# A change to a kernel

A Trainium2 kernel in raw Bass. Each change is traced through the code before it is run; then its result is given, and at the end why.

## The inputs

From the reference program:

~~~python
D_MODEL = 1024
BATCH = 1
SEQ = 512
DEPTH = 1
N_MIXERS = 2
POOL_EXPAND = 2
D_POOL = POOL_EXPAND * D_MODEL
POOL_WINDOWS = (2, 4, 8, 16)
N_POOL_GROUPS = len(POOL_WINDOWS)
POOL_GROUP = D_POOL // N_POOL_GROUPS
HEAD_DIM = 64
N_HEADS = D_MODEL // HEAD_DIM
N_KV = 4
HPG = N_HEADS // N_KV
D_ATT = N_HEADS * HEAD_DIM
D_KV = N_KV * HEAD_DIM
N_BRANCH = 3
CMP_BLOCK = 32
CMP_STRIDE = 16
CMP_HIDDEN = 4 * HEAD_DIM
SEL_BLOCK = 64
SEL_TOPN = 8
WINDOW = 256
Q_BLOCK = 64
NSA_SPLITS = (D_ATT, D_KV, D_KV, D_KV, D_KV, D_KV, D_KV, D_ATT, N_BRANCH * N_HEADS)
NSA_VALUE_SLOTS = (2, 4, 6)
D_NSA_IN = sum(NSA_SPLITS)
N_POOL_LAYERS = (DEPTH + N_MIXERS - 1) // N_MIXERS
N_NSA_LAYERS = DEPTH // N_MIXERS
DN_ALPHA = (2.0 * DEPTH) ** 0.25
DN_BETA = (8.0 * DEPTH) ** -0.25
LN_EPS = 1e-5
NEG_INF = -1e30
FORCE_SCORE = 1e9
CHUNK = 64
MIX_WIDTH = D_MODEL
CONV_W = MIX_WIDTH // 2
LRU_W = MIX_WIDTH - CONV_W
N_CONV_HEADS = 8
N_LRU_HEADS = 8
CONV_HD = CONV_W // N_CONV_HEADS
def setup_inputs(seed=0):
    out = dict(first_inputs(seed))
    for name, value in second_inputs(seed + 1).items():
        if name != "x":
            out[name + "_2"] = value
    return out
def setup_inputs(seed=0):
    import zlib
    import numpy as np
    out = dict(_drawn_inputs(seed))
    spreads = {}
    factors = {'pool_scale': 8.0,
     'norm1_g_2': 5.534,
     'conv_b_b_2': 3.409,
     'b_r_2': 21.672,
     'b_i_2': 8.0,
     'gn_a_2': 52.439,
     'gn_b_2': 59.463,
     'norm2_g_2': 25.721,
     'final_g_2': 25.55}
    for name, (base, spread) in spreads.items():
        noise = np.random.default_rng([zlib.crc32(name.encode()), seed]).standard_normal(out[name].shape)
        drawn = base * np.exp(spread * noise) if base else spread * noise
        out[name] = __import__('jax').numpy.asarray(drawn.astype(out[name].dtype))
    for name, factor in factors.items():
        out[name] = (out[name] * factor).astype(out[name].dtype)
    return out
~~~

## The kernel

This version passes the check below. Parts that the changes do not touch are left out, as marked.

~~~python
import concourse.bass as bass
from concourse import mybir
from contextlib import ExitStack
P = 128
T = 512
NT = T // P
DM = 1024
KD = DM // P
WINDOWS = (2, 4, 8, 16)
NG = len(WINDOWS)
GC = 4
PAD = 16
NKP = NG * GC
ADA_W = 512
ADA_K = KD // 2
PAIRS = (2, 3, 3, 2)
PAIR0 = (0, 2, 5, 8, 10)
NPAIR = 12
ADA_RING = 2
ADA_ACC = 3
W_OUT2_ORDER = (0, 1, 2, 4, 5, 6, 7, 3)
FIRST_LATER = 6
FETCH = 128
DVE_SLOT, ACT_SLOT = 13, 104
WSLOTS = 4
NIN = NG * 8
NWO = 16
NRES = 6
NSEQ = NIN + NWO - NRES
FIRST2 = NIN + NWO
NJ = 4
XR, GR, GCT, XA, GB = range(5)
HEADS = 8
TOPK = 16
NKEYS = 128
DKH = 64
RING = 8
PLACES = (32, 40, 48, 108, 116, 124, 132, 148)
LATER = 4
STEPS = NT * HEADS
SLOTS = HEADS * TOPK
LN_EPS = 1e-5
EPS = 1e-6
ALPHA = 2.0 ** 0.25
LOWEST = -3.0e38
C_C, C_SCALE = 0, 8
C_CONVA, C_CONVB = 24, 36
C_CBB, C_BR, C_BI, C_LAM, C_GNA, C_GNB, NPAR = 52, 56, 60, 64, 68, 72, 76
def mixers_and_peer(nc, x, xT, par, ln_g, ln_b, w_in, w_grp, w_out, w_ada, b_ada, norm1, w_in2,
                    w_r, w_i, w_out2, norm2, w_q, keysT, experts, final_g, out):
    f32, u32, f32r = mybir.dt.float32, mybir.dt.uint32, mybir.dt.float32r
    ALU, ACT, AX = mybir.AluOpType, mybir.ActivationFunctionType, mybir.AxisListType
    with ExitStack() as ctx:
        def sb(name, shape, dt=f32):
            return ctx.enter_context(nc.sbuf_tensor(name, shape, dt))
        def sem(name):
            return ctx.enter_context(nc.semaphore(name))
        XRES = (nc.sbuf_base + 31) // 32 * 32
        xres = sb("xres", [P, NT, DM])
        ada = sb("ada", [P, 6, DM])
        LNW = (nc.sbuf_base + 31) // 32 * 32
        lnw = sb("lnw", [P, 2, DM])
        ident = sb("ident", [P, P])
# ... lines 64 to 68 left out
        stats = sb("stats", [P, 17])
# ... lines 70 to 72 left out
        KB = 256
        ARENA = (nc.sbuf_base + 31) // 32 * 32
        arena = sb("arena", [P, 156 * KB])
        def view(kb, n):
            at = int(kb * KB)
            return arena[:, at:at + n]
        def parts(name, kb, slots, n):
            t = nc.alloc_sbuf_tensor_at(name, [P, slots, 2, n], f32r, offset=ARENA + int(kb * 1024))
            return t
# ... lines 82 to 114 left out
        wq = view(0, KD * DM).rearrange("p (k f) -> p k f", k=KD)
        outb = view(76, DM)
        diag = view(56, RING * P).rearrange("p (r f) -> p r f", r=RING)
        h2 = view(92, NT * DM).rearrange("p (t f) -> p t f", t=NT)
        cur = lnw[:, 1, 0:2 * NKEYS].rearrange("p (c n) -> p c n", c=2)
        cand = lnw[:, 1, 256:512].rearrange("p (a b) -> p a b", a=TOPK)
        gate, dots, acts = (lnw[:, 1, 512 + 32 * i:544 + 32 * i].rearrange("p (e n) -> p e n", e=2) for i in range(3))
        idxf = lnw[:, 1, 608:624]
        keys = view(144, HEADS * NKEYS).rearrange("p (h n) -> p h n", h=HEADS)
        h2T = lnw[:, 0, :].rearrange("p (k f) -> p k f", k=KD)
        qT = ada[:, 0, 0:2 * P].rearrange("p (a t) -> p a t", a=2)
        hot = ada[:, 0, 256:768].rearrange("p (k c a) -> p k c a", k=TOPK, c=2)
        rest = ada[:, 0, 768:1024]
# ... lines 128 to 130 left out
        def slot(n):
            return view(PLACES[n % RING], 2 * DM)
        def hl_of(n):
            if NSEQ <= n < FIRST2:
                i = n - NSEQ
                return wres_hl[:, i, :, :] if i < 4 else wres2_hl[:, i - 4, :, :]
            r = n % WSLOTS
            if r < WSLOTS - 1:
                return w_hl[:, r, :, :]
            return w_hl_lnw[:, :, :] if n < NSEQ else w_hl_top[:, :, :]
        def raw_of(n):
            if NSEQ <= n < FIRST2:
                i = n - NSEQ
                return view((76 + 8 * i if i < 4 else 60 + 8 * (i - 4)) + 4, DM)
            r = n % WSLOTS
            if r < WSLOTS - 1:
                return view(32 + 8 * r + 4, DM)
            return lnw[:, 1, :] if n < NSEQ else view(152, DM)
        def raw_arrival(n):
            if n < NSEQ:
                return raw_arr[n % WSLOTS], 16 * (n // WSLOTS + 1)
            if n < FIRST2:
                return res_arr[n - NSEQ], 16
            return raw2_arr[n % WSLOTS], 16 * ((n - FIRST2) // WSLOTS + 1)
        def mm_count(n):
            return n + 1 if n < NSEQ else n + 1 - NRES
        def ada_bank(p):
            if p >= PAIR0[NG]:
                return ps[6 + p - PAIR0[NG]]
            g = max(g for g in range(NG) if PAIR0[g] <= p)
            return ps[4 + p - PAIR0[g]]
        topv = sb("topv", [P, 2, TOPK])
        topi = sb("topi", [P, 2, TOPK], u32)
        topf = sb("topf", [P, 2, TOPK])
        best = sb("best", [P, TOPK])
        bpos = sb("bpos", [P, TOPK], u32)
        ab = sb("ab", [P, TOPK, 2], u32)
        abf = sb("abf", [P, TOPK, 2])
        iota16 = sb("iota16", [P, TOPK])
        top1 = sb("top1", [P, 1])
        esum = sb("esum", [P, 1])
        tanhs = sb("tanhs", [P, 2, TOPK])
        idx = sb("idx", [P, 2, TOPK], u32)
        ps = [ctx.enter_context(nc.psum_tensor(f"ps{i}", [P, T], f32)) for i in range(8)]
# ... lines 175 to 213 left out
        rn_ready = sem("rn_ready")
        h2n_ready = sem("h2n_ready")
        y2_mm, y2_read, h2_ready, h2_tr, h2T_ready = map(
            sem, ("y2_mm", "y2_read", "h2_ready", "h2_tr", "h2T_ready"))
        q_mm, q_copied, score_mm, score_ready = map(sem, ("q_mm", "q_copied", "score_mm", "score_ready"))
        arr = [sem(f"arr{r}") for r in range(RING)]
        slot_free = sem("slot_free")
        pool_go = sem("pool_go")
        vec_go = sem("vec_go")
        best_ready, half_tanh, idx_ready = map(sem, ("best_ready", "half_tanh", "idx_ready"))
        dots_done, gelu_done, diag_ready = map(sem, ("dots_done", "gelu_done", "diag_ready"))
        tile_mm, tile_read = sem("tile_mm"), sem("tile_read")
        out_ready, out_stored, outb_free = sem("out_ready"), sem("out_stored"), sem("outb_free")
        COLUMNS = {None: slice(0, T), 0: slice(0, P), 1: slice(P, T)}
        def root_of(n):
            return rn if n % 2 == 0 else den
        def score_out(h, c):
            return ps[6 + c][:, h % 2 * NKEYS:(h % 2 + 1) * NKEYS]
        block = ctx.enter_context(nc.Block())
        def row_on_all(row):
            return row.rearrange("(a n) -> a n", a=1).to_broadcast([P, DM])
        @block.sync
        def _(sp):
            def load_chunk(n):
                if n < NSEQ:
                    if n >= WSLOTS:
                        sp.wait_ge(w_mm, n - WSLOTS + 1)
                elif n >= FIRST2 + WSLOTS:
                    sp.wait_ge(w_mm, mm_count(n - WSLOTS))
                if n < NIN:
                    src = w_in[n // 8, n % 8, :, :]
                elif n < FIRST2:
                    src = w_out[n - NIN, :, :]
                else:
                    src = w_in2[(n - FIRST2) // 5, (n - FIRST2) % 5, :, :]
                sp.dma_start(raw_of(n), src).then_inc(raw_arrival(n)[0], 16)
            for k in range(0, KD, 2):
                sp.dma_start(xT_s[:, k:k + 2, :], xT[k * P:(k + 2) * P, :].rearrange("(k p) t -> p k t", p=P)).then_inc(xT_in[k // 2], 16)
                if k == 0:
                    load_chunk(0)
                    sp.dma_start(pars[:, :], par).then_inc(par_in, 16)
            for n in range(1, NIN + 6):
                load_chunk(n)
            sp.wait_ge(yin_ready, NKP)
            for n in range(NSEQ, NSEQ + 4):
                load_chunk(n)
            load_chunk(NIN + 6)
            sp.wait_ge(grp_mm, NKP)
            for t in range(NT):
                sp.dma_start(xres[:, t, :], x[t * P:(t + 1) * P, :]).then_inc(x_in, 16)
            for n in range(NIN + 7, NSEQ):
                load_chunk(n)
            sp.wait_ge(ada_acc, 2 * NPAIR)
            for n in range(NSEQ + 4, FIRST2):
                load_chunk(n)
            sp.wait_ge(w_mm, 40)
            sp.dma_start(lnw[:, 0, :], row_on_all(ln_g)).then_inc(ln_in, 16)
            sp.dma_start(lnw[:, 1, :], row_on_all(ln_b)).then_inc(ln_in, 16)
            sp.wait_ge(w_mm, NSEQ)
            for n in range(FIRST2, FIRST2 + WSLOTS - 1):
                load_chunk(n)
            sp.wait_ge(yout_mm, NT)
            load_chunk(FIRST2 + WSLOTS - 1)
            sp.wait_ge(bd_zero, 2)
            for e in range(2):
                r = slice(64 * e, 64 * e + 64)
                sp.dma_start(bdr[r, :, r], w_r[e, :, :, :]).then_inc(bd_in, 16)
                sp.dma_start(bdi[r, :, r], w_i[e, :, :, :]).then_inc(bd_in, 16)
            sp.dma_start(keys.rearrange("p h n -> p (h n)"), keysT).then_inc(keys_in, 16)
            for n in range(FIRST2 + WSLOTS, FIRST2 + 5 * NJ):
                load_chunk(n)
                if n == FIRST2 + 6:
                    sp.wait_ge(h1_tr, NT)
                    sp.dma_start(wout2.rearrange("p k f -> p (k f)"), w_out2).then_inc(wout2_in, 16)
            sp.wait_ge(w_mm, mm_count(FIRST2 + 5 * NJ - 1))
            sp.dma_start(wq.rearrange("p k f -> p (k f)"), w_q).then_inc(wq_in, 16)
            sp.wait_ge(h2_ready, NT)
            sp.dma_start(fing, row_on_all(final_g)).then_inc(fing_in, 16)
            with sp.Fori(0, NT, 1) as t:
                for half in range(2):
                    sp.wait_ge(out_ready, 2 * t + half + 1)
                    c = slice(half * T, (half + 1) * T)
                    sp.dma_start(out[bass.ds(t * P, P), c], outb[:, c]).then_inc(out_stored, 16)
                sp.wait_ge(out_stored, 32 * t + 32)
                sp.sem_inc(outb_free, 1)
        @block.gpsimd
        def _(pool):
            nc.gpsimd.memset(ident[:, :], 0.0).then_inc(consts, 1)
            nc.gpsimd.memset(ones[:, :], 1.0).then_inc(consts, 1)
            nc.gpsimd.iota(iota16[:, :], pattern=[[1, TOPK]], base=0, channel_multiplier=0,
                           allow_small_or_imprecise_dtypes=True).then_inc(consts, 1)
            nc.gpsimd.iota(invcnt[:, :], pattern=[[1, PAD]], base=1, channel_multiplier=0,
                           allow_small_or_imprecise_dtypes=True).then_inc(consts, 1)
            pool.wait_ge(consts, 4)
            nc.gpsimd.affine_select(out=ident[:, :], in_=ident[:, :], compare_op=ALU.not_equal, fill=1.0,
                                    base=0, pattern=[[-1, P]], channel_multiplier=1).then_inc(consts, 1)
            def load_ada(b):
                if b >= ADA_RING:
                    pool.wait_ge(ada_acc, b - ADA_RING + 1)
                pool.dma_start(adaring[:, b % ADA_RING, :, :].rearrange("p k f -> p (k f)"),
                               w_ada[b, :, :]).then_inc(ada_arr[b % ADA_RING], 16)
            def load_grp(g):
                if g:
                    pool.wait_ge(grp_mm, GC * g)
                pool.dma_start(wgrp.rearrange("p c d -> p (c d)"), w_grp[g, :, :]).then_inc(grp_arr, 16)
            pool.wait_ge(x_hi, KD)
            load_ada(0)
            load_ada(1)
            load_grp(0)
            for n in range(6):
                pool.dma_start(ada[:, n, :], row_on_all(b_ada[n * DM:(n + 1) * DM])).then_inc(bada_in, 16)
            pool.dma_start(ntmp, row_on_all(norm1)).then_inc(ntmp_in, 16)
            for b in range(ADA_RING, 2 * NPAIR):
                load_ada(b)
# ... lines 328 to 330 left out
                if b == 2 * PAIR0[2] + 3:
                    pool.wait_ge(ada_added, 4)
                    pool.dma_start(ntmp, row_on_all(norm2)).then_inc(ntmp_in, 16)
            pool.wait_ge(yout_mm, NT)
            nc.gpsimd.memset(bdr, 0.0).then_inc(bd_zero, 1)
            nc.gpsimd.memset(bdi, 0.0).then_inc(bd_zero, 1)
            pool.wait_ge(w_mm, mm_count(FIRST2 + 5 * NJ - 1))
            with pool.Fori(0, STEPS // 2, 1) as i:
                for e in range(2):
                    pool.wait_ge(idx_ready, 2 * i + e + 1)
                    pool.sem_inc(pool_go, 1)
                    for n in range(TOPK):
                        pool.wait_ge(slot_free, 2 * TOPK * i + TOPK * e + n + 1)
                        pool.sem_inc(pool_go, 1)
                        nc.gpsimd.indirect_dma_start(
                            slot(n), None, experts,
                            bass.IndirectOffsetOnAxis(ap=idx[:, e, n:n + 1], axis=0)).then_inc(arr[n % RING], 16)
        @block.tensor
        def _(pe):
            mm = nc.tensor.matmul
            def split_mm(dst, lhs, rhs, first, final):
                mm(dst, lhsT=lhs[0], rhs=rhs[0], start=first, stop=False)
                mm(dst, lhsT=lhs[0], rhs=rhs[1], start=False, stop=False)
                return mm(dst, lhsT=lhs[1], rhs=rhs[0], start=False, stop=final)
            def chunk_mm(dst, w, x_hl, x_ready=None, halves=None):
                for k in range(KD):
                    if x_ready is not None:
                        pe.wait_ge(x_ready, k + 1)
                    if halves is not None and k % (KD // 2) == 0:
                        pe.wait_ge(halves, 2 * NT - 1 + k // (KD // 2))
                    c = slice(k * P, (k + 1) * P)
                    last = split_mm(dst[:, :], (w[:, 0, c], w[:, 1, c]), (x_hl[:, k, 0, :], x_hl[:, k, 1, :]),
                                    k == 0, k == KD - 1)
                last.then_inc(w_mm, 1)
            pe.wait_ge(consts, 5)
            pe.wait_ge(vconsts, 1)
            def sum_ada(p):
                pe.wait_ge(ada_acc, 2 * p + 2)
                mm(ada_bank(p)[:, :], lhsT=ones[:, :], rhs=adaacc[:, p % ADA_ACC, :], start=True,
                   stop=True).then_inc(acc_mm, 1)
            def sum_pairs(g):
                for i in range(PAIRS[g]):
                    pe.wait_ge(z_ready, GC * g + i + 1)
                    sum_ada(PAIR0[g] + i)
# ... lines 375 to 394 left out
            def wout_mm(c, t, first, final):
                bank = ps[4 * (c // 8) + t]
                w = hl_of(NIN + c)
                for i in range(2):
                    k, f = 2 * (c % 8) + i, slice(i * T, (i + 1) * T)
                    tok = slice(t * P, (t + 1) * P)
                    last = split_mm(bank[:, :], (yin_hi[:, k, tok], yin_lo[:, k, tok]), (w[:, 0, f], w[:, 1, f]),
                                    first and i == 0, final and i == 1)
                return last
# ... lines 404 to 419 left out
            def transpose_h1(t):
                pe.wait_ge(h1_ready, t + 1)
                for k in range(KD):
                    bank = ps[t] if k < 4 else ps[4 + t]
                    last = nc.tensor.transpose(bank[:, (k % 4) * P:(k % 4 + 1) * P],
                                               h1tmp[:, t % 2, k * P:(k + 1) * P], ident[:, :])
                last.then_inc(h1_tr, 1)
# ... lines 427 to 436 left out
            def head_means(n):
                pe.wait_ge(sq_ready, n + 1)
                if n >= 2:
                    pe.wait_ge(rn_ready, n - 1)
                if n % 2:
                    pe.wait_ge(sig_ready, n + 1)
                mm(ps[7 - n % 2][:, :], lhsT=headmean[:, :], rhs=(sqb if n % 2 == 0 else sqa)[:, 0:T],
                   start=True, stop=True).then_inc(norm_mm, 1)
            read_by = {XR: xr_copied, GR: gg_ready, GCT: gc_copied, XA: v_ready, GB: ya_ready}
            for j in range(NJ):
                for s in range(5):
# ... lines 448 to 455 left out
                    if s == GR:
# ... lines 457 to 461 left out
                        mm(ps[6][:, :], lhsT=bdi[:, j, :], rhs=cx[:, 0:T], start=True, stop=True).then_inc(gates_mm, 1)
            def wout2_mm(t, half, n):
                bank = ps[(0, 2, 4, 4)[t] + half]
                k = W_OUT2_ORDER[n]
                last = mm(bank[:, :], lhsT=yT[:, t, k, :], rhs=wout2[:, k, half * T:(half + 1) * T],
                          start=n == 0, stop=n == KD - 1)
                if n == KD - 1:
                    last.then_inc(y2_mm, 1)
# ... lines 470 to 489 left out
            def transpose_h2(src, bank):
                for k in range(KD):
                    last = nc.tensor.transpose(ps[bank + k // 4][:, (k % 4) * P:(k % 4 + 1) * P],
                                               src[:, k * P:(k + 1) * P], ident[:, :])
                last.then_inc(h2_tr, 1)
            def query(h, bank):
                for k in range(KD):
                    last = mm(ps[bank][:, 0:P], lhsT=wq[:, k, (h % HEADS) * P:(h % HEADS + 1) * P],
                              rhs=h2T[:, k, :], start=(k == 0), stop=(k == KD - 1))
                last.then_inc(q_mm, 1)
            def score(h):
                for c in range(2):
                    r = slice(DKH * c, DKH * c + DKH)
                    last = mm(score_out(h, c), lhsT=qT[r, h % 2, :], rhs=keys[r, h % HEADS, :],
                              start=True, stop=True)
                last.then_inc(score_mm, 1)
            pe.wait_ge(h2_ready, 1)
            transpose_h2(h2[:, 0, :], 0)
            pe.wait_ge(v_ready, NJ)
            for n in range(2):
                wout2_mm(1, 1, n)
            pe.wait_ge(wq_in, 16)
            pe.wait_ge(keys_in, 16)
            pe.wait_ge(h2T_ready, 2)
            query(0, 0)
            wout2_mm(1, 1, 2)
            pe.wait_ge(q_copied, 1)
            pe.wait_ge(rn_ready, 2 * NJ + 2)
            score(0)
            for n in range(3, 6):
                wout2_mm(1, 1, n)
            pe.wait_ge(yT_ready, 2 * NJ + 2)
            for half in range(2):
                for n in range(6, 8):
                    wout2_mm(1, half, n)
            query(1, 1)
            pe.wait_ge(ya_ready, NJ)
            wout2_mm(2, 0, 0)
            pe.wait_ge(q_copied, 2)
            score(1)
            for half in range(2):
                for n in range(1 - half, 8):
                    wout2_mm(2, half, n)
            pe.wait_ge(y2_read, 2)
            pe.wait_ge(q_copied, 2)
            pe.sem_inc(tile_read, 2)
            def expert_step(t, e, later=False):
                h = e + 2
                for n in range(TOPK):
# ... lines 539 to 546 left out
                    if n == 1:
                        if h == HEADS:
                            pe.wait_ge(h2T_ready, 2 * t + 4)
                        query(h, 2 + h % 2)
                    if n == 5:
                        pe.wait_ge(q_copied, HEADS * t + h + 1)
                        pe.wait_ge(score_ready, 2 * HEADS * t + 2 * (h - 1))
                        score(h)
                    if n == 6 and h == HEADS - 1:
# ... lines 556 to 569 left out
        def _(act):
            def hi_part(n):
                act.wait_ge(*raw_arrival(n))
                nc.scalar.copy(hl_of(n)[:, 0, :], raw_of(n)).then_inc(hi_ready, 1)
# ... lines 574 to 582 left out
            def grp_hi_parts(g, *chunks):
                for c in chunks:
                    act.wait_ge(grp_arr, 16 * g + 16)
                    if g:
                        act.wait_ge(grp_mm, GC * g)
                    nc.scalar.copy(wgrp_hi[:, c, :], wgrp[:, c, :]).then_inc(grp_hi, 1)
                    act.wait_ge(m_ready, GC * g + c + 1)
                    nc.scalar.copy(pooled_hi[:, c, :], pooled[:, c, :]).then_inc(grp_hi, 1)
# ... lines 591 to 613 left out
            def yin_hi_part(c):
                act.wait_ge(yin_ready, c + 1)
                nc.scalar.copy(yin_hi[:, c, :], yin[:, c, :]).then_inc(yin_hi_ready, 1)
# ... lines 617 to 623 left out
            def root_of_squares(row, junk, nth):
                act.wait_ge(row_ready, nth)
                nc.scalar.activation(junk, row, ACT.Square, accum_out=stats[:, 14:15])
                act.drain()
                nc.scalar.activation(stats[:, 14:15], stats[:, 14:15], ACT.Sqrt, scale=1.0 / DM,
                                     bias=stats[:, 15:16]).then_inc(root_ready, 1)
            def h1_hi_part(t):
                act.wait_ge(h1_tr, t + 1)
                for b in range(2):
                    k, tok = slice(4 * b, 4 * b + 4), slice(t * P, (t + 1) * P)
                    nc.scalar.copy(h1T_hl[:, k, 0, tok],
                                   ps[4 * b + t][:, :].rearrange("p (k f) -> p k f", k=4)).then_inc(h1_hi, 1)
# ... lines 636 to 646 left out
            def head_root(n, part=None):
                c = COLUMNS[part]
                act.wait_ge(norm_mm, n + 1)
                if n >= 2:
                    act.wait_ge(yT_ready, n - 1)
                nc.scalar.activation(root_of(n)[:, c], ps[7 - n % 2][:, c], ACT.Sqrt,
                                     bias=stats[:, 15:16]).then_inc(rn_ready, 1)
            def next_hi(i):
                if i + 3 < 5 * NJ:
                    hi_part(FIRST2 + i + 3)
# ... lines 657 to 692 left out
            for part in range(2):
                head_root(2 * NJ - 2, part)
                head_root(2 * NJ - 1, part)
            def copy_h2T(nth, bank):
                act.wait_ge(h2_tr, nth)
                for b in range(2):
                    nc.scalar.copy(h2T[:, 4 * b:4 * b + 4, :],
                                   ps[bank + b][:, :].rearrange("p (k f) -> p k f", k=4)).then_inc(h2T_ready, 1)
            def copy_q(h, bank, nth):
                act.wait_ge(q_mm, nth)
                nc.scalar.copy(qT[:, h % 2, :], ps[bank][:, 0:P]).then_inc(q_copied, 1)
            def copy_score(h):
                act.wait_ge(score_mm, h + 1)
                for c in range(2):
                    nc.scalar.copy(cur[:, c, :], score_out(h, c)).then_inc(score_ready, 1)
            def square_half(row, half, nth):
                act.wait_ge(row_ready, nth)
                c = slice(half * T, (half + 1) * T)
                nc.scalar.activation(junk2[:, c], row[:, c], ACT.Square, accum_out=stats[:, 13 + half:14 + half])
                act.drain()
                if half == 0:
                    nc.scalar.activation(stats[:, 12:13], stats[:, 13:14], ACT.Identity, scale=1.0 / DM,
                                         bias=stats[:, 15:16])
            def root_of_halves():
                act.drain()
                nc.scalar.activation(stats[:, 14:15], stats[:, 14:15], ACT.Sqrt, scale=1.0 / DM,
                                     bias=stats[:, 12:13]).then_inc(root_ready, 1)
            for half in range(2):
                square_half(xres[:, 0, :], half, NT + 1 + half)
            root_of_halves()
            copy_h2T(1, 0)
            copy_q(0, 0, 1)
            copy_score(0)
            copy_q(1, 1, 2)
            act.wait_ge(best_ready, 1)
            nc.scalar.activation(best[:, :], best[:, :], ACT.Tanh, scale=0.5).then_inc(half_tanh, 1)
            act.wait_ge(idx_ready, 1)
            copy_score(1)
            root_of_squares(xres[:, 1, :], junk2, NT + 3)
            def act_step(step, parity, switch=None, row=None, late=None):
                for n in range(TOPK):
                    act.wait_ge(dots_done, step * TOPK + n + 1)
                    nc.scalar.activation(acts[:, parity, n:n + 1], dots[:, parity, n:n + 1], ACT.Gelu).then_inc(gelu_done, 1)
                    if row is not None and n in (1, 2):
                        square_half(outb, n - 1, row)
                    if n == 3:
                        act.wait_ge(best_ready, step + 2)
                        nc.scalar.activation(best[:, :], best[:, :], ACT.Tanh, scale=0.5).then_inc(half_tanh, 1)
                    if n == 4:
                        copy_q(parity, 2 + parity, step + 3)
                    if row is not None and n == 5:
                        root_of_halves()
                    if n == 7:
                        act.wait_ge(score_mm, step + 3)
                        for c in range(2):
                            nc.scalar.copy(cur[:, c, :], score_out(parity, c)).then_inc(score_ready, 1)
                    if n == 10 and switch is not None:
                        copy_h2T(switch + 2, 2)
                    if n == 2 and late is not None:
                        root_of_squares(xres[:, late, :], junk2, NT + 2 + late)
            for e in range(LATER):
                act_step(e, e % 2, late={1: 2, 3: 3}.get(e))
            with act.Fori(0, NT - 1, 1) as t:
                act.wait_ge(h2_tr, t + 1)
                nc.scalar.copy(h2next, h2[:, t + 1, :]).then_inc(h2n_ready, 1)
                for e in range(LATER, LATER + HEADS):
                    act_step(t * HEADS + e, e % 2, t if e == HEADS - 3 else None,
                             t + 2 * NT + 2 if e == HEADS + 1 else None)
            act.wait_ge(h2_tr, NT)
            nc.scalar.copy(h2next, h2[:, NT - 1, :]).then_inc(h2n_ready, 1)
            for e in range(LATER, HEADS):
                act_step((NT - 1) * HEADS + e, e % 2, NT - 1 if e == HEADS - 3 else None)
# ... lines 765 to 769 left out
        def _(dve):
# ... lines 771 to 783 left out
            def lo_part(n):
                dve.wait_ge(hi_ready, n + 1)
                tt(hl_of(n)[:, 1, :], raw_of(n), hl_of(n)[:, 0, :].bitcast(f32), ALU.subtract).then_inc(lo_ready, 1)
# ... lines 787 to 801 left out
            def lam_tail(part):
                if part == 0:
                    dve.wait_ge(lam_exp, 1)
                    ts(lscr[:, 0, :], lscr[:, 0, :], 1.0, None, ALU.add).then_inc(lam_one, 1)
                if part == 1:
                    dve.wait_ge(lam_ln, 1)
                    tt(lscr[:, 0, :], lscr[:, 0, :], lscr[:, 1, :], ALU.add)
                    dve.drain()
                    ts(lrate[:, 0, :], lscr[:, 0, :], -4.0, None, ALU.mult).then_inc(lrate_ready, 1)
                    ts(lrate[:, 1, :], lscr[:, 0, :], -8.0, None, ALU.mult).then_inc(lrate_ready, 1)
# ... lines 812 to 824 left out
            def ada_add(p):
                dve.wait_ge(acc_mm, p + 1)
                q, c = p // 2, slice(p % 2 * ADA_W, (p % 2 + 1) * ADA_W)
                dst = ada[:, q, c]
                dve.wait_ge(bada_in, 96)
                last = tt(dst, ada_bank(p)[:, :], dst, ALU.add)
                if q in (1, 4):
                    dve.wait_ge(ntmp_in, 16 if q == 1 else 32)
                    dve.drain()
                    last = stt(dst, dst, 1.0, ntmp[:, c], ALU.add, ALU.mult)
                last.then_inc(ada_added, 1)
# ... lines 836 to 853 left out
            def yin_lo_part(c):
                dve.wait_ge(yin_hi_ready, c + 1)
                tt(yin_lo[:, c, :], yin[:, c, :], yin_hi[:, c, :].bitcast(f32), ALU.subtract).then_inc(yin_lo_ready, 1)
            def split_grp(g, c):
                for n, (dst, src, hi) in enumerate(((wgrp_lo, wgrp, wgrp_hi), (pooled_lo, pooled, pooled_hi))):
                    dve.wait_ge(grp_hi, 2 * GC * g + 2 * c + n + 1)
                    last = tt(dst[:, c, :], src[:, c, :], hi[:, c, :].bitcast(f32), ALU.subtract)
                last.then_inc(grp_lo, 1)
            def gated(g, d):
                c = GC * g + d
                dve.wait_ge(grp_mm, c + 1)
                dve.wait_ge(z_ready, c + 1)
                stt(yin[:, c, :], ps[d][:, :], pars[:, C_SCALE + c:C_SCALE + c + 1], zs[:, d, :],
                    ALU.mult, ALU.mult).then_inc(yin_ready, 1)
# ... lines 868 to 921 left out
            def first_half(t):
                row = xres[:, t, 0:T]
                stt(row, row, ALPHA, ps[t][:, :], ALU.mult, ALU.add)
                dve.drain()
                nc.vector.bn_stats(lnst[:, t, 0:6], row)
# ... lines 927 to 934 left out
            def inverse_root(col, nth):
                dve.wait_ge(root_ready, nth)
                nc.vector.reciprocal(stats[:, col:col + 1], stats[:, col:col + 1])
                dve.drain()
            def h1_lo_part(t):
                for b in range(2):
                    dve.wait_ge(h1_hi, 2 * t + b + 1)
                    k, tok = slice(4 * b, 4 * b + 4), slice(t * P, (t + 1) * P)
                    tt(h1T_hl[:, k, 1, tok], ps[4 * b + t][:, :].rearrange("p (k f) -> p k f", k=4),
                       h1T_hl[:, k, 0, tok].bitcast(f32), ALU.subtract).then_inc(h1_lo, 1)
            dve.wait_ge(ln_in, 32)
            for t in range(NT):
# ... lines 947 to 956 left out
                inverse_root(13, 2 * t + 1)
                stt(row, row, stats[:, 13:14], lnw[:, 1, :], ALU.mult, ALU.add).then_inc(row_ready, 1)
                dve.drain()
                if t >= 2:
                    dve.wait_ge(h1_tr, t - 1)
                tt(h1, row, ada[:, 1, :], ALU.mult)
                inverse_root(14, 2 * t + 2)
                stt(h1, h1, stats[:, 14:15], ada[:, 0, :], ALU.mult, ALU.add).then_inc(h1_ready, 1)
                if t == 2:
                    h1_lo_part(0)
# ... lines 967 to 972 left out
            def par(col, j):
                return pars[:, col + j:col + j + 1]
            def head_norm(n, part=None):
                j, c = n // 2, COLUMNS[part]
                tiles = slice(c.start // P, c.stop // P)
                y, gn, k = (gg, C_GNB, NJ + j) if n % 2 == 0 else (ya, C_GNA, j)
                dve.wait_ge(rn_ready, n + 1 if part != 1 else n + 3)
                r = root_of(n)[:, c]
                nc.vector.reciprocal(r, r)
                dve.drain()
                stt(yT[:, tiles, k, :], y[:, c].rearrange("p (t f) -> p t f", f=P), par(gn, j),
                    r.rearrange("p (t f) -> p t f", f=P), ALU.mult, ALU.mult).then_inc(yT_ready, 1)
            def next_lo(i):
                if i < 5 * NJ:
                    lo_part(FIRST2 + i)
            def first_h2():
                row, hrow = xres[:, 0, :], h2[:, 0, :]
                for half in range(2):
                    c = slice(half * T, (half + 1) * T)
                    dve.wait_ge(y2_mm, half + 1)
                    last = tt(xtmp[:, c], ps[half][:, :], ada[:, 2, c], ALU.mult)
                    dve.drain()
                    tt(row[:, c], row[:, c], xtmp[:, c], ALU.add).then_inc(row_ready, 1)
                last.then_inc(y2_read, 1)
                dve.drain()
                tt(hrow, row, ada[:, 4, :], ALU.mult)
                inverse_root(14, 2 * NT + 1)
                stt(hrow, hrow, stats[:, 14:15], ada[:, 3, :], ALU.mult, ALU.add).then_inc(h2_ready, 1)
            for j in range(NJ):
                if j:
                    next_lo(5 * j + 2)
                dve.wait_ge(xr_copied, j + 1)
                w = C_CONVB + 4 * j
                c = cx[:, 0:T]
                ts(c, xrp[:, 0:T], pars[:, w:w + 1], par(C_CBB, j), ALU.mult, ALU.add)
                for k in range(1, 4):
                    dve.drain()
# ... lines 1010 to 1018 left out
                u, h, y = iu[:, 0:T], hh[:, 0:T], gg[:, 0:T]
                ts(o, o, 0.0, None, ALU.min).then_inc(om_ready, 1)
                tt(u, u, c, ALU.mult)
                dve.drain()
# ... lines 1023 to 1025 left out
                dve.wait_ge(gc_copied, j + 1)
                tt(vp[:, 2:2 + T], gcs[:, 0:T], ps[XA][:, :], ALU.mult).then_inc(v_ready, 1)
                dve.drain()
                w = C_CONVA + 3 * j
# ... lines 1030 to 1040 left out
                dve.wait_ge(gg_ready, j + 1)
                tt(y, y, h, ALU.mult).then_inc(yb_ready, 1)
                dve.wait_ge(w_mm, NSEQ + 5 * j + GB + 1)
                tt(ca, ca, ps[GB][:, :], ALU.mult).then_inc(ya_ready, 1)
            for part in range(2):
                head_norm(2 * NJ - 2, part)
                head_norm(2 * NJ - 1, part)
            first_h2()
            def h2_piece(t, piece):
# ... lines 1050 to 1056 left out
                if piece == 2:
                    dve.drain()
                    tt(row, row, xtmp, ALU.add).then_inc(row_ready, 1)
                if piece == 3:
                    dve.drain()
                    tt(hrow, row, ada[:, 4, :], ALU.mult)
                if piece == 4:
                    inverse_root(14, 2 * NT + t + 1)
                    stt(hrow, hrow, stats[:, 14:15], ada[:, 3, :], ALU.mult, ALU.add).then_inc(h2_ready, 1)
            cf = cand.rearrange("p a b -> p (a b)")
            def key_piece(c, piece):
                dve.drain()
                if piece == 0:
                    nc.vector.max(topv[:, c, 0:8], cur[:, c, :])
                    dve.drain()
                    nc.vector.max_index(topi[:, c, 0:8], topv[:, c, 0:8], cur[:, c, :])
                if piece == 1:
                    nc.vector.match_replace(rest[:, 0:NKEYS], topv[:, c, 0:8], cur[:, c, :], LOWEST)
                    dve.drain()
                    nc.vector.max(topv[:, c, 8:16], rest[:, 0:NKEYS])
                if piece == 2:
                    nc.vector.max_index(topi[:, c, 8:16], topv[:, c, 8:16], rest[:, 0:NKEYS])
                    dve.drain()
                    ts(topf[:, c, :], topi[:, c, :], float(NKEYS) if c == 0 else 1.0, None, ALU.mult)
            def pair_piece(piece):
                dve.drain()
                if piece == 0:
                    tt(cand, topv[:, 0, :].unsqueeze(2).to_broadcast([P, TOPK, TOPK]),
                       topv[:, 1:2, :].to_broadcast([P, TOPK, TOPK]), ALU.add)
                    dve.drain()
                    nc.vector.max(best[:, 0:8], cf)
                if piece == 1:
                    nc.vector.max_index(bpos[:, 0:8], best[:, 0:8], cf)
                if piece == 2:
                    nc.vector.match_replace(rest, best[:, 0:8], cf, LOWEST)
                    dve.drain()
                    nc.vector.max(best[:, 8:16], rest)
                if piece == 3:
                    nc.vector.max_index(bpos[:, 8:16], best[:, 8:16], rest)
                    nc.vector.tensor_copy(top1[:, :], best[:, 0:1])
                if piece == 4:
                    ts(best[:, :], best[:, :], top1[:, 0:1], None, ALU.subtract).then_inc(best_ready, 1)
                    ts(ab[:, :, 0], bpos[:, :], 4, None, ALU.logical_shift_right)
                    ts(ab[:, :, 1], bpos[:, :], TOPK - 1, None, ALU.bitwise_and)
                    dve.drain()
                    nc.vector.tensor_copy(abf[:, :, :], ab[:, :, :])
            def index_piece(piece, to):
                dve.drain()
                if piece == 0:
                    tt(hot, abf[:, :, :].unsqueeze(3).to_broadcast([P, TOPK, 2, TOPK]),
                       iota16[:, :].unsqueeze(1).unsqueeze(1).to_broadcast([P, TOPK, 2, TOPK]), ALU.is_equal)
                if piece == 1:
                    tt(hot, hot, topf[:, :, :].unsqueeze(1).to_broadcast([P, TOPK, 2, TOPK]), ALU.mult)
                if piece == 2:
                    nc.vector.tensor_reduce(idxf, hot.rearrange("p k c a -> p k (c a)"), AX.X, ALU.add)
                if piece == 3:
                    nc.vector.tensor_copy(idx[:, to, :], idxf).then_inc(idx_ready, 1)
            def gate_piece(piece, to):
                plus, minus = tanhs[:, 0, :], tanhs[:, 1, :]
                if piece == 0:
                    ts(plus, best[:, :], 1.0, None, ALU.add)
                    ts(minus, best[:, :], -1.0, 1.0, ALU.mult, ALU.add)
                    dve.drain()
                    nc.vector.reciprocal(minus, minus)
                if piece == 1:
                    dve.drain()
                    nc.vector.tensor_tensor_reduce(out=plus, in0=plus, in1=minus, scale=1.0, scalar=0.0, op0=ALU.mult,
                                                   op1=ALU.add, accum_out=esum[:, :])
                    dve.drain()
                    nc.vector.reciprocal(esum[:, :], esum[:, :])
                    dve.drain()
                    ts(gate[:, to, :], plus, esum[:, 0:1], None, ALU.mult)
            dve.wait_ge(score_ready, 2)
            for c in range(2):
                for piece in range(3):
                    key_piece(c, piece)
            for piece in range(5):
                pair_piece(piece)
            for piece in range(4):
                index_piece(piece, 0)
            dve.wait_ge(half_tanh, 1)
            gate_piece(0, 0)
            gate_piece(1, 0)
            dve.drain()
            for piece in range(5):
                h2_piece(1, piece)
            dve.wait_ge(score_ready, 4)
            for c in range(2):
                for piece in range(3):
# ... lines 1146 to 1149 left out
            def output(t, piece):
                c = slice(piece % 2 * T, (piece % 2 + 1) * T)
                if piece < 2:
# ... lines 1153 to 1156 left out
                    else:
                        dve.wait_ge(slot_free, (t + 1) * SLOTS + RING)
                    tt(outb[:, c], ps[piece][:, :], ada[:, 5, c], ALU.mult).then_inc(tile_read, 1)
                elif piece < 4:
                    dve.drain()
# ... lines 1162 to 1164 left out
                else:
                    if piece == 4:
                        dve.wait_ge(fing_in, 16)
                        inverse_root(14, t + 3 * NT + 1)
                    stt(outb[:, c], outb[:, c], stats[:, 14:15], fing[:, c], ALU.mult, ALU.mult).then_inc(out_ready, 1)
            beside = {(0, 0): (0, 1), (0, 8): (2, 3), (1, 8): (4, 5)}
            late_h2 = {(0, 1): (2, 0), (0, 4): (2, 1), (0, 10): (2, 2), (1, 0): (2, 3), (1, 8): (2, 4),
# ... lines 1172 to 1225 left out
_OUT = (1, T, DM)
def kernel(**inputs):
# ... lines 1228 to 1231 left out
    def channels(v):
        v = v.reshape(-1, v.shape[-1] // P, P)
        return v.transpose(2, 1, 0).reshape(P, -1)
    def k_major(w):
        return w.reshape(-1, P, w.shape[-1]).transpose(1, 0, 2).reshape(P, -1)
# ... lines 1237 to 1266 left out
    for name, v in arrays.items():
        v = np.ascontiguousarray(v)
        feeds[f"in_{name}"] = v
        args.append(nc.dram_tensor(f"in_{name}", v.shape, mybir.dt.from_np(v.dtype), kind="ExternalInput").ap())
    args.append(nc.dram_tensor("out_x", (T, DM), mybir.dt.float32, kind="ExternalOutput").ap())
# ... lines 1272 to 1275 left out
~~~

## The check

Each version is built for the chip and then run in the instruction-level simulator with its race detector on. The run must end, and the outputs must be finite and agree with the reference within bounds. A version can fail by a data race, a semaphore race, a deadlock, NaN or inf, wrong values, a read of memory that it has not written, or a refusal by the build. The simulator fills memory that was never written with NaN and refuses most reads of bytes that still belong to an earlier tile.

## Change 1, to the kernel above

~~~diff
--- before.py
+++ after.py
@@ -21,7 +21,7 @@
 W_OUT2_ORDER = (0, 1, 2, 4, 5, 6, 7, 3)
 FIRST_LATER = 6
 FETCH = 128
-DVE_SLOT, ACT_SLOT = 13, 104
+DVE_SLOT, ACT_SLOT = 127, 106
 WSLOTS = 4
 NIN = NG * 8
 NWO = 16
@@ -32,6 +32,7 @@
 XR, GR, GCT, XA, GB = range(5)
 HEADS = 8
 TOPK = 16
+EIGHT = 8
 NKEYS = 128
 DKH = 64
 RING = 8
@@ -220,6 +221,7 @@
         slot_free = sem("slot_free")
         pool_go = sem("pool_go")
         vec_go = sem("vec_go")
+        half_tr = sem("half_tr")
         best_ready, half_tanh, idx_ready = map(sem, ("best_ready", "half_tanh", "idx_ready"))
         dots_done, gelu_done, diag_ready = map(sem, ("dots_done", "gelu_done", "diag_ready"))
         tile_mm, tile_read = sem("tile_mm"), sem("tile_read")
@@ -287,7 +289,7 @@
                     sp.dma_start(wout2.rearrange("p k f -> p (k f)"), w_out2).then_inc(wout2_in, 16)
             sp.wait_ge(w_mm, mm_count(FIRST2 + 5 * NJ - 1))
             sp.dma_start(wq.rearrange("p k f -> p (k f)"), w_q).then_inc(wq_in, 16)
-            sp.wait_ge(h2_ready, NT)
+            sp.wait_ge(h2_ready, NT + 1)
             sp.dma_start(fing, row_on_all(final_g)).then_inc(fing_in, 16)
             with sp.Fori(0, NT, 1) as t:
                 for half in range(2):
@@ -337,9 +339,10 @@
             pool.wait_ge(w_mm, mm_count(FIRST2 + 5 * NJ - 1))
             with pool.Fori(0, STEPS // 2, 1) as i:
                 for e in range(2):
-                    pool.wait_ge(idx_ready, 2 * i + e + 1)
-                    pool.sem_inc(pool_go, 1)
                     for n in range(TOPK):
+                        if n % EIGHT == 0:
+                            pool.wait_ge(idx_ready, 4 * i + 2 * e + n // EIGHT + 1)
+                            pool.sem_inc(pool_go, 1)
                         pool.wait_ge(slot_free, 2 * TOPK * i + TOPK * e + n + 1)
                         pool.sem_inc(pool_go, 1)
                         nc.gpsimd.indirect_dma_start(
@@ -503,20 +506,26 @@
                     last = mm(score_out(h, c), lhsT=qT[r, h % 2, :], rhs=keys[r, h % HEADS, :],
                               start=True, stop=True)
                 last.then_inc(score_mm, 1)
-            pe.wait_ge(h2_ready, 1)
-            transpose_h2(h2[:, 0, :], 0)
+            for b in range(2):
+                pe.wait_ge(h2_ready, b + 1)
+                for k in range(4 * b, 4 * b + 4):
+                    last = nc.tensor.transpose(ps[b][:, (k % 4) * P:(k % 4 + 1) * P],
+                                               h2[:, 0, k * P:(k + 1) * P], ident[:, :])
+                last.then_inc(half_tr if b == 0 else h2_tr, 1)
             pe.wait_ge(v_ready, NJ)
-            for n in range(2):
-                wout2_mm(1, 1, n)
+            wout2_mm(1, 1, 0)
             pe.wait_ge(wq_in, 16)
             pe.wait_ge(keys_in, 16)
-            pe.wait_ge(h2T_ready, 2)
-            query(0, 0)
-            wout2_mm(1, 1, 2)
+            for k in range(KD):
+                if k % 4 == 0:
+                    pe.wait_ge(h2T_ready, k // 4 + 1)
+                last = mm(ps[0][:, 0:P], lhsT=wq[:, k, 0:P], rhs=h2T[:, k, :], start=(k == 0), stop=(k == KD - 1))
+            last.then_inc(q_mm, 1)
+            wout2_mm(1, 1, 1)
             pe.wait_ge(q_copied, 1)
             pe.wait_ge(rn_ready, 2 * NJ + 2)
             score(0)
-            for n in range(3, 6):
+            for n in range(2, 6):
                 wout2_mm(1, 1, n)
             pe.wait_ge(yT_ready, 2 * NJ + 2)
             for half in range(2):
@@ -720,13 +729,15 @@
             for half in range(2):
                 square_half(xres[:, 0, :], half, NT + 1 + half)
             root_of_halves()
-            copy_h2T(1, 0)
+            for b in range(2):
+                act.wait_ge(*((half_tr, 1), (h2_tr, 1))[b])
+                nc.scalar.copy(h2T[:, 4 * b:4 * b + 4, :],
+                               ps[b][:, :].rearrange("p (k f) -> p k f", k=4)).then_inc(h2T_ready, 1)
             copy_q(0, 0, 1)
-            copy_score(0)
             copy_q(1, 1, 2)
             act.wait_ge(best_ready, 1)
             nc.scalar.activation(best[:, :], best[:, :], ACT.Tanh, scale=0.5).then_inc(half_tanh, 1)
-            act.wait_ge(idx_ready, 1)
+            act.wait_ge(idx_ready, 2)
             copy_score(1)
             root_of_squares(xres[:, 1, :], junk2, NT + 3)
             def act_step(step, parity, switch=None, row=None, late=None):
@@ -997,7 +1008,9 @@
                 dve.drain()
                 tt(hrow, row, ada[:, 4, :], ALU.mult)
                 inverse_root(14, 2 * NT + 1)
-                stt(hrow, hrow, stats[:, 14:15], ada[:, 3, :], ALU.mult, ALU.add).then_inc(h2_ready, 1)
+                for half in range(2):
+                    c = slice(half * T, (half + 1) * T)
+                    stt(hrow[:, c], hrow[:, c], stats[:, 14:15], ada[:, 3, c], ALU.mult, ALU.add).then_inc(h2_ready, 1)
             for j in range(NJ):
                 if j:
                     next_lo(5 * j + 2)
@@ -1064,14 +1077,17 @@
                     inverse_root(14, 2 * NT + t + 1)
                     stt(hrow, hrow, stats[:, 14:15], ada[:, 3, :], ALU.mult, ALU.add).then_inc(h2_ready, 1)
             cf = cand.rearrange("p a b -> p (a b)")
-            def key_piece(c, piece):
+            def key_piece(c, piece, score=None):
+                row = cur[:, c, :] if score is None else score[c]
                 dve.drain()
                 if piece == 0:
-                    nc.vector.max(topv[:, c, 0:8], cur[:, c, :])
-                    dve.drain()
-                    nc.vector.max_index(topi[:, c, 0:8], topv[:, c, 0:8], cur[:, c, :])
+                    nc.vector.max(topv[:, c, 0:8], row)
+                    dve.drain()
+                    nc.vector.max_index(topi[:, c, 0:8], topv[:, c, 0:8], row)
                 if piece == 1:
-                    nc.vector.match_replace(rest[:, 0:NKEYS], topv[:, c, 0:8], cur[:, c, :], LOWEST)
+                    replaced = nc.vector.match_replace(rest[:, 0:NKEYS], topv[:, c, 0:8], row, LOWEST)
+                    if score is not None:
+                        replaced.then_inc(score_ready, 1)
                     dve.drain()
                     nc.vector.max(topv[:, c, 8:16], rest[:, 0:NKEYS])
                 if piece == 2:
@@ -1110,7 +1126,22 @@
                 if piece == 2:
                     nc.vector.tensor_reduce(idxf, hot.rearrange("p k c a -> p k (c a)"), AX.X, ALU.add)
                 if piece == 3:
-                    nc.vector.tensor_copy(idx[:, to, :], idxf).then_inc(idx_ready, 1)
+                    nc.vector.tensor_copy(idx[:, to, :], idxf).then_inc(idx_ready, 2)
+            def first_indices(half):
+                r = slice(EIGHT * half, EIGHT * half + EIGHT)
+                ts(ab[:, r, 0], bpos[:, r], 4, None, ALU.logical_shift_right)
+                ts(ab[:, r, 1], bpos[:, r], TOPK - 1, None, ALU.bitwise_and)
+                dve.drain()
+                nc.vector.tensor_copy(abf[:, r, :], ab[:, r, :])
+                dve.drain()
+                tt(hot[:, r], abf[:, r, :].unsqueeze(3).to_broadcast([P, EIGHT, 2, TOPK]),
+                   iota16[:, :].unsqueeze(1).unsqueeze(1).to_broadcast([P, EIGHT, 2, TOPK]), ALU.is_equal)
+                dve.drain()
+                tt(hot[:, r], hot[:, r], topf[:, :, :].unsqueeze(1).to_broadcast([P, EIGHT, 2, TOPK]), ALU.mult)
+                dve.drain()
+                nc.vector.tensor_reduce(idxf[:, r], hot[:, r].rearrange("p k c a -> p k (c a)"), AX.X, ALU.add)
+                dve.drain()
+                nc.vector.tensor_copy(idx[:, 0, r], idxf[:, r]).then_inc(idx_ready, 1)
             def gate_piece(piece, to):
                 plus, minus = tanhs[:, 0, :], tanhs[:, 1, :]
                 if piece == 0:
@@ -1126,14 +1157,19 @@
                     nc.vector.reciprocal(esum[:, :], esum[:, :])
                     dve.drain()
                     ts(gate[:, to, :], plus, esum[:, 0:1], None, ALU.mult)
-            dve.wait_ge(score_ready, 2)
+            dve.wait_ge(score_mm, 1)
             for c in range(2):
                 for piece in range(3):
-                    key_piece(c, piece)
-            for piece in range(5):
-                pair_piece(piece)
-            for piece in range(4):
-                index_piece(piece, 0)
+                    key_piece(c, piece, (score_out(0, 0), score_out(0, 1)))
+            pair_piece(0)
+            pair_piece(1)
+            dve.drain()
+            first_indices(0)
+            pair_piece(2)
+            pair_piece(3)
+            dve.drain()
+            ts(best[:, :], best[:, :], top1[:, 0:1], None, ALU.subtract).then_inc(best_ready, 1)
+            first_indices(1)
             dve.wait_ge(half_tanh, 1)
             gate_piece(0, 0)
             gate_piece(1, 0)
~~~

### Trace

1. Diff inventory.
- `DVE_SLOT, ACT_SLOT` become 127 and 106. Their uses are left out.
- `EIGHT = 8` and semaphore `half_tr` are new.
- SP waits for `h2_ready` at NT + 1 = 5.
- Pool waits on `idx_ready` twice per step, and increments `pool_go` one more time.
- PE transposes h2 tile 0 in two halves (ps[0], ps[1]), splits the waits of query(0), and shifts the `wout2_mm(1, 1, n)` calls.
- ACT copies h2T by halves, loses `copy_score(0)`, and waits for `idx_ready` 2.
- DVE writes h2 tile 0 in halves, and reads the first scores straight from ps[6] and ps[7]. `match_replace` increments `score_ready`. `index_piece` increments by 2, and `first_indices` is new.

2. Constants. `EIGHT` is used only in printed lines. The slot constants are used in left-out lines, so nothing is assumed from them. `half_tr` is created by `sem("half_tr")` before use. It has one increment, on the fourth transpose, and one wait for 1.

3. `h2_ready`. first_h2 now gives 1 and 2, and `h2_piece` piece 4 gives one each for tiles 1, 2 and 3, total 5. SP's wait is 5, which matches. PE waits for 1 then 2. The first half covers columns 0:512, k 0 to 3, and the second covers k 4 to 7. DVE writing columns 512:1024 beside PE reading 0:512 touches different bytes.

4. Halved transposes and query(0). ACT waits `half_tr` 1 and copies ps[0], giving `h2T_ready` 1. It waits `h2_tr` 1 and copies ps[1], giving 2. PE's query(0) starts into ps[0] after `h2T_ready` 1, so ACT has left ps[0]. k = 4 waits for 2. ACT's remaining copy reads ps[1], another bank. query(1, 1) writes ps[1] after `h2T_ready` 2 was met. The old slots of transposes into ps[0] and ps[1] needed DVE's reads of y2 finished. Those precede `h2_ready` in DVE order, and the row root on ACT depends on them through `row_ready`.

5. `wout2_mm(1, 1, n)` now runs n = 0, then 1, then 2 to 5, then 6 and 7. Each n appears once, start at 0 and stop at 7, all in ps[3]. query(0) in ps[0] and score(0) in ps[6] and ps[7] lie in other banks, so the open group keeps its bits.

6. `idx_ready`. first_indices gives 1 and 2, and each later `index_piece(3, to)` gives 2, so step s ends at 2s + 2. Pool at i = 0, e = 0 waits 1 (n = 0) and 2 (n = 8). At e = 1 it waits 3 and 4, met at 4. At i = 15, e = 1 it waits 63 and 64, and step 31 ends at 64. The pool may read idx columns 0:8 while DVE writes 8:16 of parity 0, which are different bytes. ACT's wait moves from 1 to 2, the last index of step 0. The general notes say compute semaphores step by 1, while `.then_inc` takes an amount. Nothing printed shows a refusal. `pool_go` now rises 18 per step, and no printed line waits on it.

7. first_indices. bpos 0:8 is written by pair_piece(1), and a drain follows. ab, abf, hot and idxf each have a drain between writer and reader. Shapes: hot[:, r] is [P, 8, 2, 16], its rearranged form [P, 8, 32], and the reduction's output [P, 8]. `topf` for both c is written in key_piece piece 2, with drains after. For half 1, bpos 8:16 comes from pair_piece(3), drained. `top1` is written there too and drained before the subtract. ACT's Tanh on `best` follows `best_ready`, and first_indices(1) does not touch `best`.

8. `hot` is ada[:, 0, 256:768] and `rest` is 768:1024. pair_piece(2) writes rest only after draining, and `cand` in lnw 256:512 stays untouched by first_indices. Clean.

9. Direct score reads. DVE waits `score_mm` 1, incremented by the second of score(0)'s matmuls. The tensor engine completes matmuls in order, so both banks are written. VectorE may read fp32 PSUM, and each instruction has one PSUM tensor. The last reader of each bank is `match_replace`, which increments `score_ready` to 1 and 2. ACT's increments for score(1) come after `idx_ready` 2, later in DVE order, so the two incrementing engines are ordered and values 3 and 4 are ACT's.

10. What did the removed `copy_score(0)` carry? score_out(h, c) is `ps[6 + c][:, h % 2 * NKEYS:...]`. score(0) uses columns 0:128 and score(1) columns 128:256 of the same two banks. Formerly ACT ran copy_score(0) and then copy_q(1, 1, 2). PE's `pe.wait_ge(q_copied, 2)` before score(1) therefore also meant that score(0) had been read out of ps[6] and ps[7].

11. The same chain now: ACT runs copy_q(0), then copy_q(1), which waits only `q_mm` 2. After score(0), PE waits `yT_ready` 10, `ya_ready` 4 and `q_copied` 2. DVE's increments of `yT_ready` and `ya_ready` come before first_h2, thus before its key pieces. `q_copied` 2 comes from ACT, after nothing of DVE's key pieces: ACT's first wait on later DVE work is `best_ready` 1, placed after copy_q(1). PE has no wait on `score_ready` here. The `score_ready` wait in expert_step stands before score(2).

12. So is score(1), writing ps[6] and ps[7], ordered after DVE's `max`, `max_index` and `match_replace` reading the same banks on all partitions? No printed line orders them. The bytes are disjoint, but the Trainium skill's PSUM page says that a TensorE write and a VectorE read in the same bank and quadrant at once collide even at disjoint columns, and that guarding must be by bank. Between them PE has eight wout2 matmuls, query(1) and one more, while DVE has about six short PSUM reads. Ordinary timing may keep them apart, but elapsed time is not a semaphore order.

13. Remaining places. score(2) overwrites columns 0:128 after `score_ready` 2, DVE's two match_replaces, so the overlapping bytes are guarded. copy_score(1) writes `cur`, which step 0 no longer reads. After score(0), ACT reads ps[6] and ps[7] only after `idx_ready` 2, past DVE's direct reads. No wait cycle appears: DVE needs `score_mm` 1, and PE reaches score(0) with waits that DVE has already served.

14. Weighing. Counts, shapes and values are consistent, so values, hang and NaN look unlikely. The one fault is the unordered bank sharing between score(1) on PE and the step-0 key search on DVE, lost with `copy_score(0)`. It is reported only if the race detector judges banks by order and not by bytes or moment. The forecast is a data race by PSUM bank conflict, with a real chance that it goes unseen.

Verdict before the run: it fails with a data race (chance of passing: 37 in 100).

### Result

The version failed with a data race.

~~~text
PsumBankConflict: PSUM bank conflict (core 0): PE WRITE(ps6) and the earlier DVE READ(ps6) both use PSUM bank 6, partitions 0-31, and nothing orders them: the earlier instruction is DVE instruction #501 and engine PE is only synchronized with DVE instructions through #498.
Prior Instruction I-6659 : DVE MatchReplace out=[dt.float32@ada_set+768:[[6144, 128], [1, 128]]] in=[dt.float32@topv_set:[[32, 128], [1, 8]], dt.float32@ps6_set:[[512, 128], [1, 128]]] imm_value=-3e+38  update:S[score_ready]++1
Current Instruction I-2755 :  PE Matmult wait:S[q_copied]>=2 out=[dt.float32@ps6_set+128:[[512, 128], [1, 128]]] in=[dt.float32@arena_set+36992:[[39936, 64], [1, 128]], dt.float32@ada_set+128:[[6144, 64], [1, 128]]] start_tensor_calc=True stop_tensor_calc=True tile_size=(64, 128) tile_position=(0, 0) 
~~~

## Trying a fix

Steps 10 to 12 found it: I-2755 is `score(1)` writing ps6 from column 128, waiting only for `q_copied` 2, and I-6659 is DVE's `match_replace` reading ps6 columns 0:128. PE must wait for `score_ready` 2, which also covers ps7, before `score(1)`.

~~~diff
--- before.py
+++ after.py
@@ -536,4 +536,5 @@
             wout2_mm(2, 0, 0)
             pe.wait_ge(q_copied, 2)
+            pe.wait_ge(score_ready, 2)
             score(1)
             for half in range(2):
~~~

The two `match_replace` increments are the last reads of ps6 and ps7, so the wait closes both banks. DVE reaches them needing only `score_mm` 1, so no cycle forms. ACT's increments 3 and 4 follow `idx_ready` 2 and therefore the counted two. The remaining risk is a second fault hidden in left-out lines, such as a wait tied to the old `pool_go` or `idx_ready` counts or to the slot constants. A pass is likelier than not. Chance of passing: 77 in 100.

The patched version passed the check.

The run confirms that the wait cures the fault for ps6 and ps7 in the simulator; the patched version was not run on a chip. It gives up any overlap of `score(1)`, and of the `wout2_mm(2, half, n)` calls behind it in PE's order, with the step-0 reads of ps6 and ps7, and keeps the direct reads. "waiting only for `q_copied` 2" is true of the matmul's own wait; PE waits for `yT_ready` 10 and `ya_ready` 4 before it too. No run tested the other hunks alone.

## Why change 1 failed

The deciding rule is on the Trainium skill's PSUM page: engines are kept apart by bank and quadrant, not by address. Before the change, ACT ran `copy_score(0)` ahead of `copy_q(1, 1, 2)`, so PE's one wait on ACT's count also released both banks. By that page a real overlap on a chip raises `PSUM_COLLISION` and can return wrong read data. No run shows whether the two overlap in time there.

The trace in hindsight. Steps 10 to 12 decided the case, and they hold. So do the recounts: `h2_ready` totals 5, Pool's last wait on `idx_ready` is for 64, `pool_go` rises 18 per step, and PE issues eight `wout2_mm` calls, `query(1, 1)` and one more between the two scores.

Step 14's doubt, whether the detector judges by order rather than by bytes or moment, is settled: it reports disjoint columns because "nothing orders them". The pass of the patched version also supports the closures on counts, shapes and deadlock in the simulator.

To carry over. When a PSUM evacuation copy is removed and another engine reads the bank directly, check which semaphore counts of the old engine also told PE that the bank was free. Check every later PE write to that bank and quadrant, even at other columns.
